# A change to a kernel

A Trainium2 kernel in Tile for eight cores. Each change is traced through the code before it is run; then its result is given, and at the end why.

## The inputs

From the reference program:

~~~python
D_MODEL = 1024
BATCH = 1
SEQ = 1024
DEPTH = 1
GRID_W = 64
MEM_LEN = 256
ML_HEADS = 4
ML_WIDTH = D_MODEL // 2
ML_DIM = ML_WIDTH // ML_HEADS
ML_CHUNK = 128
NA_HEADS = 8
NA_WIDTH = D_MODEL - ML_WIDTH
NA_DIM = NA_WIDTH // NA_HEADS
NA_ROWS = 8
NA_COLS = 16
XA_HEADS = 4
XA_DIM = D_MODEL // XA_HEADS
D_FF = 128 * ((8 * D_MODEL // 3 + 127) // 128)
IN_COLS = 4 * ML_WIDTH + 4 * ML_HEADS + 3 * NA_WIDTH
DN_ALPHA = (2.0 * DEPTH) ** 0.25
DN_BETA = (8.0 * DEPTH) ** -0.25
LN_EPS = 1e-5
kernel_name = "hybrid_mlstm_natten_encoder"
_drawn_inputs = setup_float32
def setup_float32(seed: int = 0) -> dict:
    key = jax.random.key(0)
    ks = jax.random.split(key, 28)
    L = DEPTH
    nrm = lambda k, shape: jax.random.normal(k, shape, jnp.float32)
    fb = jnp.linspace(3.0, 6.0, ML_HEADS, dtype=jnp.float32)
    f_fwd = 4 * ML_WIDTH + ML_HEADS
    f_bwd = 4 * ML_WIDTH + 3 * ML_HEADS
    b_in = 0.02 * nrm(ks[5], (L, IN_COLS))
    b_in = b_in.at[:, f_fwd:f_fwd + ML_HEADS].add(fb).at[:, f_bwd:f_bwd + ML_HEADS].add(fb)
    return {
        'x': nrm(ks[0], (BATCH, SEQ, D_MODEL)),
        'mem': nrm(ks[1], (BATCH, MEM_LEN, D_MODEL)),
        'ln_in_w': 1.0 + 0.02 * nrm(ks[2], (D_MODEL,)),
        'ln_in_b': 0.02 * nrm(ks[3], (D_MODEL,)),
        'w_in': nrm(ks[4], (L, D_MODEL, IN_COLS)) * D_MODEL ** -0.5,
        'b_in': b_in,
        'ml_norm_w': 1.0 + 0.02 * nrm(ks[6], (L, ML_WIDTH)),
        'na_rpb': 0.02 * nrm(ks[7], (L, NA_HEADS, 2 * NA_ROWS - 1, 2 * NA_COLS - 1)),
        'w_mix_out': nrm(ks[8], (L, D_MODEL, D_MODEL)) * (D_MODEL ** -0.5 * DN_BETA),
        'b_mix_out': 0.02 * nrm(ks[9], (L, D_MODEL)),
        'ln1_w': 1.0 + 0.02 * nrm(ks[10], (L, D_MODEL)),
        'ln1_b': 0.02 * nrm(ks[11], (L, D_MODEL)),
        'w_xq': nrm(ks[12], (L, D_MODEL, D_MODEL)) * D_MODEL ** -0.5,
        'w_xkv': nrm(ks[13], (L, D_MODEL, 2 * D_MODEL)) * D_MODEL ** -0.5,
        'w_xo': nrm(ks[14], (L, D_MODEL, D_MODEL)) * (D_MODEL ** -0.5 * DN_BETA),
        'b_xo': 0.02 * nrm(ks[15], (L, D_MODEL)),
        'ln2_w': 1.0 + 0.02 * nrm(ks[16], (L, D_MODEL)),
        'ln2_b': 0.02 * nrm(ks[17], (L, D_MODEL)),
        'w_up': nrm(ks[18], (L, D_MODEL, 2 * D_FF)) * D_MODEL ** -0.5,
        'b_up': 0.02 * nrm(ks[19], (L, 2 * D_FF)),
        'w_dw': nrm(ks[20], (L, 3, 2 * D_FF)) * 3.0 ** -0.5,
        'b_dw': 0.02 * nrm(ks[21], (L, 2 * D_FF)),
        'w_down': nrm(ks[22], (L, D_FF, D_MODEL)) * (D_FF ** -0.5 * DN_BETA),
        'b_down': 0.02 * nrm(ks[23], (L, D_MODEL)),
        'ln3_w': 1.0 + 0.02 * nrm(ks[24], (L, D_MODEL)),
        'ln3_b': 0.02 * nrm(ks[25], (L, D_MODEL)),
    }
def setup_float32(seed=0):
    import zlib
    import numpy as np
    out = dict(_drawn_inputs(seed))
    spreads = {}
    factors = {'ml_norm_w': 21.518,
     'na_rpb': 171.859,
     'b_mix_out': 11.62,
     'ln1_w': 2.793,
     'ln1_b': 2.737,
     'b_xo': 3.286,
     'ln2_w': 2.724,
     'ln2_b': 2.698,
     'b_up': 6.462,
     'b_dw': 6.243,
     'b_down': 13.011,
     'ln3_w': 23.203,
     'ln3_b': 22.851}
    for name, (base, spread) in spreads.items():
        noise = np.random.default_rng([zlib.crc32(name.encode()), seed]).standard_normal(out[name].shape)
        drawn = base * np.exp(spread * noise) if base else spread * noise
        out[name] = jnp.asarray(drawn.astype(out[name].dtype))
    for name, factor in factors.items():
        out[name] = (out[name] * factor).astype(out[name].dtype)
    return out
def setup_inputs():
    return {k: jnp.asarray(v).astype(jnp.bfloat16) for k, v in setup_float32(0).items()}
~~~

## The kernel

This version passes the check below. Parts that the changes do not touch are left out, as marked.

~~~python
from contextlib import ExitStack
import numpy as np
import ml_dtypes
from concourse import mybir, bass
from concourse.libnrt import PhysicalAddress, get_dma_mask_from_physical, logical_to_physical_core_id
A = mybir.AluOpType
AF = mybir.ActivationFunctionType
AX = mybir.AxisListType
BF = mybir.dt.bfloat16
F32 = mybir.dt.float32
GROUPS = [list(range(8))]
ALPHA = 2.0 ** 0.25
EPS = 1e-5
def input_shard_spec():
    ab = ("core_a", "core_b")
    al = ("core_a", "core_b", "hbm")
    return {
        "x": (None, al, None),
        "mem": (None, "hbm", None),
        "ml_norm_w": (None, ab),
        "na_rpb": (None, al, None, None),
        "w_xq": (None, None, ab),
        "w_xo": (None, ab, None),
    }
def kernel(tc, ins, outs):
# ... lines 26 to 29 left out
    hi = np.float32(ALPHA).astype(bf16)
    lo = (np.float64(ALPHA) - hi.astype(np.float64)).astype(bf16)
# ... lines 32 to 44 left out
    fl = np.zeros((128, 128))
# ... lines 46 to 58 left out
    NOSYNC = mybir.DependencyInfo(mybir.DependencyClass.NoSync, mybir.DependencyReason.DATA)
    SYNC = mybir.DependencyInfo(mybir.DependencyClass.Sync, mybir.DependencyReason.DATA)
    with (
# ... lines 62 to 65 left out
        tc.tile_pool(name="dr", bufs=1, space=bass.MemoryType.DRAM) as dr,
    ):
        ET = mybir.EngineType
        es.enter_context(tc.manual_schedule(engines={ET.PE, ET.Pool}))
        mix_stack = es.enter_context(ExitStack())
        mix = mix_stack.enter_context(tc.sbuf_pool(name="mix", bufs=1))
        T = lambda shape, dt, name: mix.tile(shape, dt, name=name)
        S = lambda shape, dt, name: sb.tile(shape, dt, name=name)
        def bank(name):
            return pp.tile([128, 512], F32, name=name, tag="bank")
        def bankb(name):
            return pp.tile([128, 8, 128], BF, name=name, tag="bank")
        def coll(pieces, stream=None, **kw):
            args = {} if stream is None else {"stream": stream}
            with tc.collective(
                replica_groups=GROUPS, shared_outs=[o for o, _ in pieces], sems=len(pieces), **args
            ) as cc:
                incs = []
                for (o, i), r in zip(pieces, cc.sems):
                    incs.append(cc.remote_dma_broadcast_einops(o, i, remote_sem=r, **kw))
                for (o, i), r, inc in zip(pieces, cc.sems, incs):
                    cc.wait_inc(r, inc, acquire=[o])
            return cc
        def chip(arm):
            rank = arm.logical % 8
            base = arm.logical - rank
            return rank, [logical_to_physical_core_id(base + r, arm.node_id_4, trn_type="TRN2") for r in range(8)]
        def to_partner(cc, dst, src):
            for arm in tc.SwitchCoreId([ET.Pool]):
                rank, phys = chip(arm)
                to = PhysicalAddress.from_phys(phys[rank ^ 1], node_id=arm.node_id_4)
                mask = get_dma_mask_from_physical(phys[rank], phys[rank ^ 1])
                cc.remote_dma(dst, src, remote_sem=cc.sems[0], pid=to.pnc, routing_id=to.rid, dma_engine_mask=mask)
                cc.wait_inc(
                    cc.sems[0], bin(get_dma_mask_from_physical(phys[rank ^ 1], phys[rank])).count("1"), acquire=[dst]
                )
# ... lines 102 to 112 left out
        rpd = dr.tile([15, 128], BF, name="rpd")
# ... lines 114 to 117 left out
        win = sb.tile([128, 8, 708], BF, name="win", tag="Aall")
# ... lines 119 to 123 left out
        HCOL = {0: 0, 1: 128, 2: 512, 3: 256}
        NCOL = {0: 384, 1: 448, 2: 640}
        def load_win(n):
            return nc.sync.dma_start(
                out=win[:, :, HCOL[n] : HCOL[n] + 128], in_=wi[:, :, ds(head * 128 + 512 * n, 128)]
            )
# ... lines 130 to 155 left out
        def rstd_of(var_ap, out_ap_, n):
            tmp = rot.tile([128, n], F32, name="rstd_tmp")
            nc.vector.tensor_scalar_add(tmp[:], var_ap, EPS)
            nc.gpsimd.tensor_tensor(out=out_ap_, in0=tmp[:], in1=nhalf[:, 0:n], op=A.pow)
        def ln_stats(quarters):
            st = rot.tile([128, 4, 6], F32, name="ln_st")
            mv = rot.tile([128, 2], F32, name="ln_mv")
            rs = rot.tile([128, 1], F32, name="ln_rs")
            nm = rot.tile([128, 1], F32, name="ln_nm")
            for c, part in enumerate(quarters):
                nc.vector.bn_stats(out=st[:, c, :], in_=part)
            nc.vector.bn_aggr(out=mv[:], in_=st[:, 0 : len(quarters), :])
            rstd_of(mv[:, 1:2], rs[:], 1)
            nc.vector.scalar_tensor_tensor(out=nm[:], in0=mv[:, 0:1], scalar=-1.0, in1=rs[:], op0=A.mult, op1=A.mult)
            return mv, rs, nm
        def layernorm_T(quarters, wcol, bcol, name, mid=None, warm=(0, 0), done=None):
            mv, rs, nm = ln_stats(quarters)
            xn = sb.tile([128, 1024], BF, name="xn_" + name, tag="xn")
# ... lines 174 to 186 left out
            h = sb.tile([128, 8, 128], BF, name="hT_" + name, tag="hTl", bufs=2)
# ... lines 188 to 204 left out
        def keep_warm(n):
            p = bank("warm")
            for _ in range(n):
                nc.tensor.matmul(p[:], lhsT=warm_src[:, 0:128], rhs=warm_src[:], start=True, stop=True)
        THREE = ((0, 512), (512, 768), (768, 1024))
        TWO = ((0, 512), (512, 1024))
        def resid_banks(hT_, bias_row, name, spans=THREE):
            ps = []
            for lo, hi in spans:
                p = bank(f"po_{name}{lo}")
                nc.tensor.matmul(p[:, 0 : hi - lo], lhsT=orow[:], rhs=bias_row[:, lo:hi], start=True, stop=False)
                for kk in range(lo // 128, hi // 128):
                    c0 = 128 * kk - lo
                    for w in (aih, ail):
                        nc.tensor.matmul(p[:, c0 : c0 + 128], lhsT=hT_[:, kk, :], rhs=w, start=False, stop=False)
                ps.append(p[:, 0 : hi - lo])
            return ps
        def resid_quarters(ps):
            return [ps[0][:, 0:256], ps[0][:, 256:512], ps[1], ps[2]]
        def accumulate(ps, terms, stop, spans=THREE):
            for p, (lo, hi) in zip(ps, spans):
                for n, (lhsT, rhs) in enumerate(terms):
                    nc.tensor.matmul(p, lhsT=lhsT, rhs=rhs[:, lo:hi], start=False, stop=(stop and n == len(terms) - 1))
        warm = S([1, 4], F32, "warm")
# ... lines 229 to 231 left out
        def load_vti(xi):
            pvin = bankb("pvin")
            nc.tensor.transpose(pvin[:, 0, 0:16], vin[:, :], idb[0:16, 0:16])
            cp = nc.vector.tensor_copy(out=vti[:], in_=pvin[:, 0, 0:16])
            tc.add_manual_dep(cp.ins, xi.ins.name, NOSYNC, reason="behind the statistics")
# ... lines 237 to 240 left out
        hT = [sb.tile([128, 8, 2, 128], BF, name=f"hTg{a}", tag=f"big{a}") for a in range(4)]
        c0 = coll([(hT[a][:], h0T[:, 2 * a : 2 * a + 2, :]) for a in range(4)], repeat="R p k t -> S p R k t")
        H = lambda r, k: hT[k // 2][:, r, k % 2, :]
        flag = S([128, 1], F32, "flag")
        fl_i = nc.gpsimd.memset(flag[:], 0.0)
        tc.add_manual_dep(fl_i.ins, c0.last_trigger.ins.name, NOSYNC, reason="behind the allgather")
# ... lines 247 to 249 left out
        def later(dma, inst=None):
            tc.add_manual_dep(dma.ins, (inst or fl_i).ins.name, SYNC, reason="behind the allgather")
        later(nc.sync.dma_start(out=btr[0:64], in_=toe))
        later(nc.sync.dma_start(out=btr[64:128], in_=toe))
        later(nc.sync.dma_start(out=cf[:], in_=c_f32[:, :, :]))
        later(nc.sync.dma_start(out=cna[:], in_=c_na[:, :]))
        later(load_win(1))
        later(nc.sync.dma_start(out=selt[:], in_=c_sel[ds(pid, 1), :, :].rearrange("a p n -> (a p) n")))
# ... lines 258 to 262 left out
        later(nc.sync.dma_start(out=vec[32:33, :], in_=ins["ml_norm_w"][:, :]))
        mem = T([128, 1024], BF, "mem")
        later(nc.sync.dma_start(out=mem[:], in_=ins["mem"][0]))
# ... lines 266 to 270 left out
        later(nc.sync.dma_start(out=wxk[:], in_=kv[:, :, ds(head * 256, 256)]))
        later(nc.sync.dma_start(out=wxq[:], in_=ins["w_xq"][0].rearrange("(k p) n -> p k n", p=128)))
        later(nc.sync.dma_start(out=wxv[:], in_=kv[:, :, ds(head * 256 + 1024, 256)]))
        later(nc.sync.dma_start(out=wxo[:], in_=ins["w_xo"][0].rearrange("(k p) n -> p k n", p=128)))
        vecf = S([10, 352], BF, "vecf")
        two = lambda nm: ins[nm][0].rearrange("(s c) -> s c", s=2)[:, ds(pid * 352, 352)]
        later(nc.sync.dma_start(out=vecf[0:2, :], in_=two("b_up")))
        later(nc.sync.dma_start(out=vecf[2:4, :], in_=two("b_dw")))
# ... lines 279 to 281 left out
        rows = {}
# ... lines 283 to 287 left out
        def behind_ln(op):
            tc.add_manual_dep(op.ins, ln_in_end[0].ins.name, NOSYNC, reason="behind the first layer norm")
# ... lines 290 to 332 left out
        oth = ds(4 - half * 4, 4)
        def proj_part(p, c0_, rsel, ks):
            for k in ks:
                nc.tensor.matmul(
                    p[:], lhsT=win[:, k, c0_ : c0_ + 128], rhs=hT[k // 2][:, rsel, k % 2, :], start=(k == 0), stop=(k == 7)
                )
        def proj(c0_, rsel, name):
            p = bank("pj_" + name)
            proj_part(p, c0_, rsel, range(8))
            return p
        p_n = [bank("pj_n0"), bank("pj_n1")]
        def v_part(a):
            for p, base, c0_ in ((pvr, half * 4, 512), (pwr, 4 - half * 4, 640)):
                for i in range(4):
                    for k in (2 * a, 2 * a + 1):
                        nc.tensor.matmul(
                            p(i), lhsT=hT[a][:, ds(base + i, 1), k % 2, :].rearrange("p a t -> p (a t)"),
                            rhs=win[:, k, c0_:708], start=False, stop=(k == 7), skip_group_check=True,
                        )
# ... lines 352 to 383 left out
        def na_max(pr):
            nm = rot.tile([128, 1], F32, name="na_nm")
            nc.vector.tensor_reduce(out=nm[:], in_=npS[pr][:], axis=AX.X, op=A.max, negate=True)
            P = nP[pr] = rot.tile([128, 512], BF, name="na_P")
            sm = rot.tile([128, 1], F32, name="na_sm")
            nc.scalar.activation(P[:], npS.pop(pr)[:], AF.Exp, bias=nm[:], accum_out=sm[:])
            nrc[pr] = sm
        def na_norm(pr):
            rc = rot.tile([128, 1], F32, name="na_rc")
            nc.vector.reciprocal(rc[:], nrc.pop(pr)[:])
            Pn = nPn[pr] = rot.tile([128, 512], BF, name="na_Pn")
            nc.vector.tensor_scalar(out=Pn[:], in0=nP.pop(pr)[:], scalar1=rc[:], scalar2=None, op0=A.mult)
        def na_t(pr):
            pT = bankb("pT")
            Pn = nPn.pop(pr)
            for m in range(4):
                nc.tensor.transpose(pT[:, m, :], Pn[:, 128 * m : 128 * m + 128], idb)
            PT = nPT[pr] = rot.tile([128, 4, 128], BF, name="na_PT")
            nc.scalar.copy(PT[:], pT[:, 0:4, :])
        pOs = {}
        def na_o(pr):
# ... lines 405 to 408 left out
            PT = nPT.pop(pr)
# ... lines 410 to 422 left out
        wf, wb = [], []
        def ml_own(i):
# ... lines 425 to 427 left out
            df = rot.tile([128, 512], BF, name="d_f")
            if i < 3:
                nc.scalar.activation(df[:, c0 + 128 : 512], mb[:, 0, c0 + 128 : 512], AF.Exp, bias=gs[:, i : i + 1], scale=-1.0)
            if i > 0:
                nc.scalar.activation(df[:, 0:c0], mb[:, 1, 0:c0], AF.Exp, bias=gs[:, 4 + i : 5 + i], scale=-1.0)
            tf = T([128, 512], BF, f"w_f{i}")
            tb_ = T([128, 2, 128], BF, f"w_b{i}")
            if i < 3:
                nc.vector.tensor_tensor(out=tf[:, c0 + 128 : 512], in0=pS[:, c0 + 128 : 512], in1=df[:, c0 + 128 : 512], op=A.mult)
            if i > 0:
                nc.vector.tensor_tensor(out=tf[:, 0:c0], in0=pS[:, 0:c0], in1=df[:, 0:c0], op=A.mult)
            nc.vector.tensor_tensor(
                out=tb_[:], in0=pS[:, c0 : c0 + 128].unsqueeze(1).broadcast_to([128, 2, 128]), in1=dd[:, :, i, :], op=A.mult
            )
            wf.append(tf)
            wb.append(tb_)
        for a in range(4):
            if a == 3:
                v_part(a)
            for c in range(2):
                proj_part(p_n[c], 384, slice(4 * c, 4 * c + 4), (2 * a, 2 * a + 1))
            if a < 3:
                v_part(a)
# ... lines 451 to 462 left out
        sp = T([128, 2, 8], F32, "g_sp")
        nc.scalar.activation(sp[:], fx, AF.Softplus, scale=-1.0)
        nc.scalar.activation(warm[:, 3:4], sp[0:1, 0, 0:1], AF.Exp)
        nc.vector.tensor_tensor_scan(
            out=pre[:, 0, 1:9], data0=sp[:, 0, :], data1=z8[:], initial=0.0, op0=A.add, op1=A.add
        )
        nc.vector.tensor_tensor_scan(
            out=pre[:, 1, 0:8][:, ::-1], data0=sp[:, 1, ::-1], data1=z8[:], initial=0.0, op0=A.add, op1=A.add
        )
        for c in range(2):
            cs_ = slice(512 * c, 512 * c + 512)
            nc.scalar.activation(nkT[:, cs_], p_n[c][64:128, :], AF.Identity, bias=bcol[64:128, 3:4])
            nc.vector.tensor_scalar(
                out=nqT[:, cs_], in0=p_n[c][0:64, :], scalar1=bcol[0:64, 3:4], scalar2=0.125, op0=A.add, op1=A.mult
            )
        p_k = bank("pj_k")
        proj_part(p_k, 128, own, range(4))
        pA = bank("pA")
        for d_, tri in ((0, trif), (1, trib)):
            nc.tensor.matmul(pA[:, 8 * d_ : 8 * d_ + 8], lhsT=tri, rhs=sp[:, d_, :], start=True, stop=False)
# ... lines 483 to 486 left out
        nc.vector.tensor_tensor(
            out=g[:].rearrange("p (d b) -> p d b", d=2), in0=pA[:, 0:16].rearrange("p (d b) -> p d b", d=2), in1=igt, op=A.add
        )
        gs = T([128, 16], F32, "gs")
# ... lines 491 to 501 left out
        for d_ in range(2):
            nc.gpsimd.tensor_tensor(
                out=md[:, d_], in0=gs[:, 4 * d_ : 4 * d_ + 4].unsqueeze(2).broadcast_to([128, 4, 128]),
                in1=msk[:, d_, :].unsqueeze(1).broadcast_to([128, 4, 128]), op=A.subtract,
# ... lines 506 to 508 left out
        for j in range(2):
            nc.scalar.copy(vaug[:, 2 * j : 2 * j + 2, 0:128], pvv[j][:, :, 0:128])
        nc.scalar.activation(mkT[:], p_k[:], AF.Identity, bias=bcol[:, 1:2])
        na_s(0)
        pX = bank("pX")
        for n in range(2):
            nc.tensor.transpose(pX[:, 128 * n : 128 * n + 128], xm[:, n : n + 1].broadcast_to([128, 128]), idf)
        pg = [bank("pgb0"), bank("pgb1")]
        for d_ in range(2):
            for i in range(4):
# ... lines 519 to 526 left out
        for d_ in range(2):
            nc.vector.tensor_scalar(
                out=ini[:, d_ : d_ + 1], in0=xb[:, 0:1], scalar1=selt[:, 1 - d_ : 2 - d_], scalar2=0.0, op0=A.mult, op1=A.max
            )
        ninx = T([128, 1], F32, "ninx")
        nc.vector.tensor_scalar(out=ninx[:], in0=xb[:, 1:2], scalar1=0.0, scalar2=-1.0, op0=A.max, op1=A.mult)
        inx = T([128, 1], F32, "inx")
        nc.vector.tensor_tensor(out=inx[:], in0=ini[:, 0:1], in1=ini[:, 1:2], op=A.max)
        ex = T([128, 4], F32, "ex")
        nc.scalar.activation(ex[:], gs[:, 12:16], AF.Exp, bias=ninx[:])
        vx = T([128, 4, 130], BF, "vx")
        nc.gpsimd.tensor_tensor(out=vx[:], in0=vaug[:], in1=ex[:].unsqueeze(2).broadcast_to([128, 4, 130]), op=A.mult)
        na_max(0)
        na_s(1)
        p_q = proj(0, own, "q")
        nc.scalar.activation(mqT[:], p_q[:], AF.Identity, bias=bq[:], scale=dh)
        pko = bankb("pko")
        for b in range(4):
# ... lines 545 to 550 left out
        def diag(d_):
            nc.gpsimd.tensor_tensor(
                out=md[:, d_], in0=md[:, d_], in1=mb[:, d_, :].rearrange("p (a b) -> p a b", a=4), op=A.subtract
            )
            nc.scalar.activation(
                dd[:, d_].rearrange("p a b -> p (a b)"), md[:, d_].rearrange("p a b -> p (a b)"), AF.Exp
            )
# ... lines 558 to 567 left out
        mrow = T([8, 128], F32, "mrow")
        nc.sync.dma_start(out=mrow[:], in_=mb[0:1, :, :].rearrange("o d (b t) -> o (d b) t", b=4))
        ml_own(0)
        ml_own(1)
        qx = T([128, 512], BF, "qx")
        nc.scalar.activation(
            qx[:], mb[:].rearrange("p d t -> p (d t)")[:, ds(512 - half * 512, 512)], AF.Exp, bias=inx[:], scale=-1.0
        )
        nc.vector.tensor_tensor(out=qx[:], in0=qx[:], in1=mqT[:], op=A.mult)
        na_t(0)
        ml_own(2)
        nc.gpsimd.tensor_copy(out=nve[:, :, 1, :], in_=nve[:, :, 0, :])
        nc.gpsimd.tensor_copy(out=nvo[0:64], in_=nve[64:128, 0:7])
        nc.gpsimd.tensor_copy(out=nvo[64:128], in_=nve[0:64, 1:8])
        na_norm(1)
        na_s(2)
        pC = bank("pC")
        for b in range(4):
            nc.tensor.matmul(pC[:, 0:129], lhsT=ko[:, b, :], rhs=vx[:, b, 0:129], start=(b == 0), stop=(b == 3))
        Cs = T([128, 130], BF, "Cs")
        nc.vector.tensor_copy(out=Cs[:, 0:129], in_=pC[:, 0:129])
        to_partner(cc_partner, Cx[:, 0:129], Cs[:, 0:129])
        partner.__exit__(None, None, None)
        flag_c = S([128, 1], F32, "flag_c")
        fl_c = nc.gpsimd.memset(flag_c[:], 0.0)
        wout = T([128, 8, 1024], BF, "wout")
        later(nc.sync.dma_start(out=wout[:], in_=ins["w_mix_out"][0].rearrange("(k p) n -> p k n", p=128)), fl_c)
        wup = S([128, 8, 704], BF, "wup")
        wu = ins["w_up"][0].rearrange("(k p) n -> p k n", p=128)
        later(nc.sync.dma_start(out=wup[:, :, 0:352], in_=wu[:, :, ds(pid * 352, 352)]), fl_c)
        later(nc.sync.dma_start(out=wup[:, :, 352:704], in_=wu[:, :, ds(pid * 352 + 2816, 352)]), fl_c)
        ml_own(3)
        na_max(2)
# ... lines 601 to 604 left out
        th = T([128, 512], BF, "th")
        nc.scalar.activation(th[:], p_o[:], AF.Tanh, bias=hb[:], scale=0.5)
        na_norm(2)
        na_max(3)
        pc = bank("pc")
        nc.tensor.transpose(pc[:, 0:8], mrow[:, :], idf[0:8, 0:8])
        na_t(2)
# ... lines 612 to 616 left out
        nc.vector.tensor_tensor(out=ems[:], in0=pc[:, 0:8].rearrange("p (b a) -> p a b", b=2), in1=ems[:], op=A.subtract)
        nc.scalar.activation(ems[:], ems[:], AF.Exp, scale=-1.0)
        vt = S([128, 33], F32, "vt")
        pvt = bankb("pvt2")
# ... lines 621 to 624 left out
        th1 = T([128, 512], BF, "th1")
        nc.gpsimd.tensor_scalar(out=th1[:], in0=th[:], scalar1=1.0, scalar2=wm[:], op0=A.add, op1=A.mult)
        hm = T([128, 4, 128], F32, "hm")
        st4 = T([128, 4, 6], F32, "st4")
# ... lines 629 to 632 left out
        def ml_acc(tb):
            pc_ = accs[tb] = bank("pacc")
            acc = pc_[:, 0:258].rearrange("p (a b) -> p a b", a=2)
            cs_ = slice(128 * tb, 128 * tb + 128)
            vv = lambda i: vaug[:, i, 0:129]
            kw = dict(stop=False, skip_group_check=True)
            nc.tensor.matmul(acc[:, 0, :], lhsT=wb[tb][:, 0, :], rhs=vv(tb), start=True, **kw)
            nc.tensor.matmul(acc[:, 1, :], lhsT=wb[tb][:, 1, :], rhs=vv(tb), start=False, **kw)
            for i in range(4):
                if i != tb:
                    nc.tensor.matmul(acc[:, 0 if i < tb else 1, :], lhsT=wf[i][:, cs_], rhs=vv(i), start=False, **kw)
        for tb in range(4):
            ml_acc(tb)
# ... lines 646 to 656 left out
        na_max(5)
        A2 = lambda tb: accs[tb][:, 0:258].rearrange("p (a b) -> p a b", a=2)
        dn = T([128, 4, 2], F32, "dn")
        hf = T([128, 4, 128], F32, "hf")
        for tb in range(4):
            nc.vector.scalar_tensor_tensor(
                out=dn[:, tb], in0=A2(tb)[:, :, 128], scalar=-1.0, in1=ems[:, tb, :], op0=A.mult, op1=A.max
            )
        for tb in range(4):
# ... lines 666 to 669 left out
        for tb in range(4):
            nc.vector.scalar_tensor_tensor(
                out=hm[:, tb, :], in0=A2(tb)[:, 1, 0:128], scalar=dn[:, tb, 1:2], in1=hf[:, tb, :], op0=A.mult, op1=A.add
            )
        for tb in range(4):
# ... lines 675 to 690 left out
        def wq_transposed(dt):
            pwt = bankb("pwt")
            for k in range(8):
                nc.tensor.transpose(pwt[:, k, :], wxq[:, k, 128 * dt : 128 * dt + 128], idb)
            nc.scalar.copy(wqT[:, dt], pwt[:])
        kT = T([128, 2, 128], BF, "xkT")
        vT = T([128, 2, 128], BF, "xvT")
        def kvproj(w, p):
            for dt in range(2):
                for k in range(8):
                    nc.tensor.matmul(
                        p[:, 128 * dt : 128 * dt + 128], lhsT=w[:, k, 128 * dt : 128 * dt + 128],
                        rhs=memT[:, k, :], start=(k == 0), stop=(k == 7),
                    )
# ... lines 705 to 709 left out
        for tb in range(4):
            nc.vector.tensor_scalar(
                out=hn[:, tb, :], in0=hm[:, tb, :], scalar1=mv4[:, tb, 0:1], scalar2=rs4[:, tb : tb + 1],
                op0=A.subtract, op1=A.mult,
            )
        wq_transposed(1)
        pk = bank("pk")
        kvproj(wxk, pk)
        nc.vector.tensor_scalar(
            out=kT[:].rearrange("p a b -> p (a b)"), in0=pk[:, 0:256], scalar1=1.0 / 16.0, scalar2=None, op0=A.mult
        )
        pvx = bank("pvx")
        kvproj(wxv, pvx)
        nc.vector.tensor_copy(out=vT[:].rearrange("p a b -> p (a b)"), in_=pvx[:, 0:256])
# ... lines 724 to 729 left out
        nc.vector.tensor_tensor(
            out=send_m[:, own, :], in0=th1[:].rearrange("p (a b) -> p a b", a=4), in1=pH[:, 0:4, :], op=A.mult
        )
        recv_m = T([128, 8, 128], BF, "recv_m")
        recv_n = T([128, 8, 128], BF, "recv_n")
        coll([(recv_m[:], send_m[:])], stream="m", rearrange="R p S f -> S p R f")
        Aall = sb.tile([128, 8, 8, 128], BF, name="Aall", tag="Aall")
        Ball = S([128, 8, 1024], BF, "Ball")
        Ac = T([128, 8, 128], BF, "Ac")
        Bc = T([128, 1024], BF, "Bc")
        def a_half(c):
            p = bank("pa")
            for kk in range(4):
                for dt in range(2):
                    nc.tensor.matmul(
                        p[:, 128 * kk : 128 * kk + 128], lhsT=wqT[:, dt, 4 * c + kk, :], rhs=kT[:, dt, :],
                        start=(dt == 0), stop=(dt == 1),
                    )
            half_ = slice(4 * c, 4 * c + 4)
            dst = Ac[:, half_, :].rearrange("p a b -> p (a b)")
            if c:
                nc.vector.tensor_copy(out=dst, in_=p[:])
            else:
                nc.scalar.copy(dst, p[:])
        na_t(7)
        na_o(6)
        na_o(7)
        coll([(recv_n[:], send_n[:])], stream="n", rearrange="R p S f -> S p R f")
        a_half(0)
        a_half(1)
        coll([(Aall[:], Ac[:])], stream="a", repeat="R p k m -> S p R k m")
        vf = S([128, 3, 10], F32, "vf")
        pvf = bankb("pvf")
        for i in range(3):
            n = 128 if i < 2 else 96
            nc.tensor.transpose(pvf[0:n, i, 0:10], vecf[:, 128 * i : 128 * i + n], idb[0:10, 0:10])
        for i in range(3):
            n = 128 if i < 2 else 96
            nc.vector.tensor_copy(out=vf[0:n, i, :], in_=pvf[0:n, i, 0:10])
        ps = resid_banks(h0T, rows["b_mix_out"], "mix")
        accumulate(
            ps,
            [(recv_m[:, ds(quarter + 2 * h, 1), :].rearrange("p a t -> p (a t)"), wout[:, h, :]) for h in range(4)],
            False,
        )
        yT = T([128, 4, 128], BF, "yT")
        v = recv_n[:].rearrange("p (h a) t -> p h a t", a=2)
        nc.vector.tensor_tensor(out=yT[:], in0=v[:, :, 0, :], in1=v[:, :, 1, :], op=A.add)
        accumulate(ps, [(yT[:, h, :], wout[:, 4 + h, :]) for h in range(4)], True)
        def prepare_b(xi):
            for c in range(2):
                p = bank("pb")
                for dt in range(2):
                    nc.tensor.matmul(
                        p[:], lhsT=vT[:, dt, :], rhs=wxo[:, dt, 512 * c : 512 * c + 512], start=(dt == 0), stop=(dt == 1)
                    )
                if c:
                    nc.vector.tensor_copy(out=Bc[:, 512 * c : 512 * c + 512], in_=p[:])
                else:
                    nc.scalar.copy(Bc[:, 512 * c : 512 * c + 512], p[:])
            coll([(Ball[:], Bc[:])], stream="b", repeat="R p n -> S p R n")
        h1T = layernorm_T(
            resid_quarters(ps), lambda k: vt[:, k : k + 1], lambda k: vt[:, 8 + k : 9 + k], "1", mid=prepare_b, warm=(2, 0)
        )
        flag2 = S([128, 1], F32, "flag2")
        fl2 = nc.gpsimd.memset(flag2[:], 0.0)
        mix_stack.close()
        late = es.enter_context(tc.sbuf_pool(name="late", bufs=1, reuse_waits="tile"))
        T = lambda shape, dt, name: late.tile(shape, dt, name=name)
        wdn = [T([128 if i < 2 else 96, 8, 1024], BF, f"wdn{i}") for i in range(3)]
        wd = ins["w_down"][0].rearrange("(r q) n -> q r n", q=352)
        def load_wdn(i, fl):
            n = 128 if i < 2 else 96
            for c in range(2):
                later(nc.sync.dma_start(
                    out=wdn[i][:, 4 * c : 4 * c + 4], in_=wd[128 * i : 128 * i + n, 4 * c : 4 * c + 4, :]), fl)
        load_wdn(0, fl2)
        w3 = T([128, 1024], BF, "w3")
        b3 = T([128, 1024], BF, "b3")
        PxT = T([128, 8, 128], BF, "PxT")
        pP = {}
        pxh = {}
        E, Px, sm = {}, {}, {}
        def xa_s(hh):
            pxh[hh] = bank("pxs")[:, 0:256]
            for k in range(8):
                nc.tensor.matmul(
                    pxh[hh], lhsT=h1T[:, k, :], rhs=Aall[:, 2 * hh : 2 * hh + 2, k, :], start=(k == 0), stop=(k == 7)
                )
        def xa_exp(hh):
            nm = rot.tile([128, 1], F32, name="xa_nm")
            nc.vector.tensor_reduce(out=nm[:], in_=pxh[hh], axis=AX.X, op=A.max, negate=True)
            sm[hh] = rot.tile([128, 1], F32, name="xa_sm")
            E[hh] = rot.tile([128, 256], BF, name="xa_E")
            nc.scalar.activation(E[hh][:], pxh[hh], AF.Exp, bias=nm[:], accum_out=sm[hh][:])
        def xa_norm(hh):
            nc.vector.reciprocal(sm[hh][:], sm[hh][:])
            Px[hh] = rot.tile([128, 256], BF, name="xa_P")
            nc.vector.tensor_scalar(out=Px[hh][:], in0=E[hh][:], scalar1=sm[hh][:], scalar2=None, op0=A.mult)
        def xa_t(hh):
            pP[hh] = bankb("pP")
            for m in range(2):
                nc.tensor.transpose(pP[hh][:, m, :], Px[hh][:, 128 * m : 128 * m + 128], idb)
        def xa_e(hh):
            src = pP[hh][:, 0:2, :]
            if hh % 2:
                nc.scalar.copy(PxT[:, 2 * hh : 2 * hh + 2, :], src)
            else:
                nc.vector.tensor_copy(out=PxT[:, 2 * hh : 2 * hh + 2, :], in_=src)
        for hh in range(4):
            xa_s(hh)
            xa_exp(hh)
            if hh:
                xa_norm(hh - 1)
        ps = resid_banks(h1T, rows["b_xo"], "xa")
        xa_norm(3)
        for hh in range(4):
            xa_t(hh)
            xa_e(hh)
        for ks in ((0, 4), (4, 8)):
            accumulate(ps, [(PxT[:, k, :], Ball[:, k, :]) for k in range(*ks)], ks[1] == 8)
        h2T = layernorm_T(resid_quarters(ps), lambda k: vt[:, 16 + k : 17 + k], lambda k: vt[:, 24 + k : 25 + k], "2", warm=(8, 5))
        hg = [sb.tile([128, 8, 2, 128], BF, name=f"h2g{a}", tag=f"big{a}") for a in range(4)]
        coll([(hg[a][:], h2T[:, 2 * a : 2 * a + 2, :]) for a in range(4)], stream="h", repeat="R p k t -> S p R k t")
        ps = resid_banks(h2T, rows["b_down"], "dn", TWO)
        flag3 = S([128, 1], F32, "flag3")
        fl3 = nc.gpsimd.memset(flag3[:], 0.0)
        load_wdn(1, fl3)
        load_wdn(2, fl3)
        later(nc.sync.dma_start(out=w3[:], in_=ins["ln3_w"][0:1, :].broadcast_to([128, 1024])), fl3)
        later(nc.sync.dma_start(out=b3[:], in_=ins["ln3_b"][0:1, :].broadcast_to([128, 1024])), fl3)
        hs = {}
        for s in range(2):
            for i in range(3):
                t = T([128, 1026], BF, f"ffn_h{s}{i}")
                nc.gpsimd.memset(t[:, 0:1], 0.0)
                nc.gpsimd.memset(t[:, 1025:1026], 0.0)
                hs[s, i] = t
        nc.scalar.activation(warm[:, 0:1], h2T[0:1, 0, 0:1], AF.Gelu)
        wb1 = T([128, 2, 3], F32, "wb1")
        for s in range(2):
            for i in range(3):
                n = 128 if i < 2 else 96
                nc.vector.tensor_tensor(
                    out=wb1[0:n, s, i : i + 1], in0=vf[0:n, i, 6 + s : 7 + s], in1=vf[0:n, i, s : s + 1], op=A.mult
                )
        nn = lambda i: 128 if i < 2 else 96
        tap = lambda s, i, t: vf[0 : nn(i), i, 4 + 2 * t + s : 5 + 2 * t + s]
        hsrc = lambda s, i, c, t: hs[s, i][0 : nn(i), 512 * c + t : 512 * c + t + 512]
        pu, cva = {}, {}
        ysend = [T([nn(i), 8, 128], BF, f"ysend{i}") for i in range(3)]
        recv_y = [T([nn(i), 8, 128], BF, f"recv_y{i}") for i in range(3)]
        def up_mm(s, i, c, ks):
            if ks[0] == 0:
                pu[s, i, c] = bank("pu")
            n = nn(i)
            c0 = 352 * s + 128 * i
            for k in ks:
                nc.tensor.matmul(
                    pu[s, i, c][0:n, :], lhsT=wup[:, k, c0 : c0 + n], rhs=hg[k // 2][:, 4 * c : 4 * c + 4, k % 2, :],
                    start=(k == 0), stop=(k == 7),
                )
        def evac(s, i, c):
            n = nn(i)
            p = pu.pop((s, i, c))
            nc.scalar.activation(
                hs[s, i][0:n, 1 + 512 * c : 513 + 512 * c], p[0:n, :], AF.Identity, bias=vf[0:n, i, s : s + 1]
            )
            a0 = cva[s, i, c] = late.tile([128, 512], F32, name="cv_a", bufs=8)
            nc.scalar.activation(a0[0:n, :], p[0:n, :], AF.Identity, bias=wb1[0:n, s, i : i + 1], scale=tap(s, i, 1))
        def conv_dve(i, c):
            for t in (0, 2):
                for s in range(2):
                    a0 = cva[s, i, c]
                    nc.vector.scalar_tensor_tensor(
                        out=a0[0 : nn(i), :], in0=hsrc(s, i, c, t), scalar=tap(s, i, t), in1=a0[0 : nn(i), :],
                        op0=A.mult, op1=A.add,
                    )
        def glu(i, c):
            n = nn(i)
            ge = rot.tile([128, 512], BF, name="ffn_ge")
            nc.scalar.activation(ge[0:n, :], cva[0, i, c][0:n, :], AF.Gelu, bias=vf[0:n, i, 2:3])
            nc.vector.scalar_tensor_tensor(
                out=ysend[i][:, 4 * c : 4 * c + 4, :].rearrange("p a b -> p (a b)"), in0=cva[1, i, c][0:n, :],
                scalar=vf[0:n, i, 3:4], in1=ge[0:n, :], op0=A.add, op1=A.mult,
            )
        def send_y(i):
            coll([(recv_y[i][:], ysend[i][:])], stream=f"y{i}", rearrange="R p S f -> S p R f")
        quad = lambda i: [(s, i, c) for c in range(2) for s in range(2)]
        for a in range(4):
            for q in quad(0):
                up_mm(*q, (2 * a, 2 * a + 1))
        for q in quad(0):
            evac(*q)
        for q in quad(1)[:2]:
            up_mm(*q, range(8))
        conv_dve(0, 0)
        for q in quad(1)[2:]:
            up_mm(*q, range(8))
        evac(*quad(1)[0])
        evac(*quad(1)[1])
        conv_dve(0, 1)
        glu(0, 0)
        glu(0, 1)
        send_y(0)
        for q in quad(2)[:2]:
            up_mm(*q, range(8))
        evac(*quad(1)[2])
        evac(*quad(1)[3])
        conv_dve(1, 0)
        conv_dve(1, 1)
        for q in quad(2)[2:]:
            up_mm(*q, range(8))
        for q in quad(2)[:2]:
            evac(*q)
        glu(1, 0)
        for q in quad(2)[2:]:
            evac(*q)
        glu(1, 1)
        send_y(1)
        og = sb.tile([128, 8, 1024], BF, name="og", tag="Aall")
        nc.gpsimd.memset(og[:], 0.0)
        for c in range(2):
            conv_dve(2, c)
            glu(2, c)
        send_y(2)
        for i in range(3):
            accumulate(ps, [(recv_y[i][:, r, :], wdn[i][:, r, :]) for r in range(8)], i == 2, TWO)
        mv, rs, nm = ln_stats(ps)
        xn3 = T([128, 512], BF, "xn3")
        ob = T([128, 1024], BF, "ob")
        t0 = T([128, 512], F32, "ln3_t")
        cols = [slice(256 * q, 256 * q + 256) for q in range(4)]
        halves = [slice(0, 512), slice(512, 1024)]
        nc.vector.scalar_tensor_tensor(
            out=t0[:], in0=ps[0], scalar=mv[:, 0:1], in1=w3[:, 0:512], op0=A.subtract, op1=A.mult
        )
        for q in range(2):
            nc.scalar.activation(xn3[:, cols[q]], ps[1][:, cols[q]], AF.Identity, bias=nm[:], scale=rs[:])
        for q in range(2):
            nc.vector.scalar_tensor_tensor(
                out=ob[:, cols[q]], in0=t0[:, cols[q]], scalar=rs[:], in1=b3[:, cols[q]], op0=A.mult, op1=A.add
            )
        for q in range(2):
            nc.vector.tensor_tensor(out=xn3[:, cols[q]], in0=xn3[:, cols[q]], in1=w3[:, cols[2 + q]], op=A.mult)
            nc.vector.tensor_tensor(out=ob[:, cols[2 + q]], in0=xn3[:, cols[q]], in1=b3[:, cols[2 + q]], op=A.add)
        flow = [(0, 1, 4, cols[0]), (1, 4, 8, cols[0]), (2, 1, 4, cols[1]), (3, 4, 8, cols[1]),
                (4, 1, 4, halves[1]), (5, 4, 8, cols[2]), (6, 4, 8, cols[3])]
        with tc.collective(replica_groups=GROUPS, shared_outs=[og[:]], sems=7, stream="o") as cc:
            for arm in tc.SwitchCoreId([ET.Pool]):
                rank, phys = chip(arm)
                mask = [get_dma_mask_from_physical(p, phys[0]) for p in phys]
                to = PhysicalAddress.from_phys(phys[0], node_id=arm.node_id_4)
                if rank == 0:
                    cc.wait_entry_barrier(synchronizes=[og[:]])
                for n, lo, hi, q in flow:
                    if lo <= rank < hi:
                        cc.remote_dma(
                            og[:, rank, q], ob[:, q], remote_sem=cc.sems[n],
                            pid=to.pnc, routing_id=to.rid, dma_engine_mask=mask[rank],
                        )
                    if rank == 0:
                        cc.wait_inc(
                            cc.sems[n], sum(bin(m).count("1") for m in mask[lo:hi]), acquire=[og[:, lo:hi, q]]
                        )
        ov = out_ap.rearrange("(r p) n -> p r n", p=128)
        for q in halves:
            nc.scalar.dma_start(out=ov[:, 0, q], in_=ob[:, q])
        for n, lo, hi, q in flow:
            nc.sync.dma_start(out=ov[:, lo:hi, q], in_=og[:, lo:hi, q])
~~~

## The check

Each version is built for the chip and then run in the instruction-level simulator with its race detector on. The run must end, and the outputs must be finite and agree with the reference within bounds. A version can fail by a data race, a semaphore race, a deadlock, NaN or inf, wrong values, a read of memory that it has not written, or a refusal by the build. The simulator fills memory that was never written with NaN and refuses most reads of bytes that still belong to an earlier tile. Tile gives a tile its slot at its first write; tiles of one tag take their slots in the order in which the code first writes them, while other ready work may be reordered; a deadlock over slots is found when the kernel is built.

## Change 1, to the kernel above

~~~diff
--- before.py
+++ after.py
@@ -766,6 +766,13 @@
         for i in range(3):
             n = 128 if i < 2 else 96
             nc.vector.tensor_copy(out=vf[0:n, i, :], in_=pvf[0:n, i, 0:10])
+        vpx = S([128, 2, 5], F32, "vpx")
+        for s in range(2):
+            nc.gpsimd.tensor_copy(out=vpx[64 * s : 64 * s + 64, 0, :], in_=vf[0:64, 2, s::2])
+            for c in range(2):
+                nc.gpsimd.tensor_copy(
+                    out=vpx[64 * c + 32 * s : 64 * c + 32 * s + 32, 1, :], in_=vf[64:96, 2, s::2]
+                )
         ps = resid_banks(h0T, rows["b_mix_out"], "mix")
         accumulate(
             ps,
@@ -793,16 +800,29 @@
         )
         flag2 = S([128, 1], F32, "flag2")
         fl2 = nc.gpsimd.memset(flag2[:], 0.0)
+        wpx = S([128, 8, 192], BF, "wpx")
+        for n, lo, hi in ((0, 256, 320), (128, 320, 352)):
+            nc.gpsimd.tensor_copy(
+                out=wpx[:, :, n : n + 2 * (hi - lo)].rearrange("p k (s c) -> p k s c", s=2),
+                in_=wup[:].rearrange("p k (s c) -> p k s c", s=2)[:, :, :, lo:hi],
+            )
         mix_stack.close()
         late = es.enter_context(tc.sbuf_pool(name="late", bufs=1, reuse_waits="tile"))
         T = lambda shape, dt, name: late.tile(shape, dt, name=name)
-        wdn = [T([128 if i < 2 else 96, 8, 1024], BF, f"wdn{i}") for i in range(3)]
+        wdn = [T([128, 8 if i < 2 else 6, 1024], BF, f"wdn{i}") for i in range(3)]
         wd = ins["w_down"][0].rearrange("(r q) n -> q r n", q=352)
         def load_wdn(i, fl):
-            n = 128 if i < 2 else 96
+            if i < 2:
+                for c in range(2):
+                    later(nc.sync.dma_start(
+                        out=wdn[i][:, 4 * c : 4 * c + 4], in_=wd[128 * i : 128 * i + 128, 4 * c : 4 * c + 4, :]), fl)
+                return
             for c in range(2):
+                later(nc.sync.dma_start(out=wdn[2][0:96, 3 * c : 3 * c + 3], in_=wd[256:352, 3 * c : 3 * c + 3, :]), fl)
+            for j in range(2):
                 later(nc.sync.dma_start(
-                    out=wdn[i][:, 4 * c : 4 * c + 4], in_=wd[128 * i : 128 * i + n, 4 * c : 4 * c + 4, :]), fl)
+                    out=wdn[2][96:128, 3 * j : 3 * j + 3],
+                    in_=wd[256:352, 6 + j, :].rearrange("(b q) n -> q b n", q=32)), fl)
         load_wdn(0, fl2)
         w3 = T([128, 1024], BF, "w3")
         b3 = T([128, 1024], BF, "b3")
@@ -854,107 +874,146 @@
         ps = resid_banks(h2T, rows["b_down"], "dn", TWO)
         flag3 = S([128, 1], F32, "flag3")
         fl3 = nc.gpsimd.memset(flag3[:], 0.0)
+        load_wdn(2, fl3)
         load_wdn(1, fl3)
-        load_wdn(2, fl3)
         later(nc.sync.dma_start(out=w3[:], in_=ins["ln3_w"][0:1, :].broadcast_to([128, 1024])), fl3)
         later(nc.sync.dma_start(out=b3[:], in_=ins["ln3_b"][0:1, :].broadcast_to([128, 1024])), fl3)
-        hs = {}
+        hs = {(s, i): T([128, 1026], BF, f"ffn_h{s}{i}") for s in range(2) for i in range(2)}
+        hp = T([128, 1026], BF, "ffn_hp")
+        hx = T([128, 514], BF, "ffn_hx")
+        for t in (*hs.values(), hp):
+            nc.gpsimd.memset(t[:, 0:1], 0.0)
+            nc.gpsimd.memset(t[:, 1025:1026], 0.0)
+        nc.gpsimd.memset(hx[0:64, 0:1], 0.0)
+        nc.gpsimd.memset(hx[64:128, 513:514], 0.0)
+        og = sb.tile([128, 8, 1024], BF, name="og", tag="Aall")
+        nc.gpsimd.memset(og[:], 0.0)
+        nc.scalar.activation(warm[:, 0:1], h2T[0:1, 0, 0:1], AF.Gelu)
+        par = {}
         for s in range(2):
-            for i in range(3):
-                t = T([128, 1026], BF, f"ffn_h{s}{i}")
-                nc.gpsimd.memset(t[:, 0:1], 0.0)
-                nc.gpsimd.memset(t[:, 1025:1026], 0.0)
-                hs[s, i] = t
-        nc.scalar.activation(warm[:, 0:1], h2T[0:1, 0, 0:1], AF.Gelu)
-        wb1 = T([128, 2, 3], F32, "wb1")
-        for s in range(2):
-            for i in range(3):
-                n = 128 if i < 2 else 96
-                nc.vector.tensor_tensor(
-                    out=wb1[0:n, s, i : i + 1], in0=vf[0:n, i, 6 + s : 7 + s], in1=vf[0:n, i, s : s + 1], op=A.mult
-                )
-        nn = lambda i: 128 if i < 2 else 96
-        tap = lambda s, i, t: vf[0 : nn(i), i, 4 + 2 * t + s : 5 + 2 * t + s]
-        hsrc = lambda s, i, c, t: hs[s, i][0 : nn(i), 512 * c + t : 512 * c + t + 512]
+            for i in range(2):
+                par[s, i] = vf[:, i, s::2]
+        par["p"], par["x"] = vpx[:, 0, :], vpx[:, 1, :]
+        wb1 = T([128, 6], F32, "wb1")
+        wb = {}
+        for n, (key, v) in enumerate(par.items()):
+            wb[key] = wb1[:, n : n + 1]
+            nc.vector.scalar_tensor_tensor(
+                out=wb[key], in0=v[:, 3:4], scalar=v[:, 0:1], in1=v[:, 1:2], op0=A.mult, op1=A.add
+            )
         pu, cva = {}, {}
-        ysend = [T([nn(i), 8, 128], BF, f"ysend{i}") for i in range(3)]
-        recv_y = [T([nn(i), 8, 128], BF, f"recv_y{i}") for i in range(3)]
-        def up_mm(s, i, c, ks):
+        ysend = [T([128 if i < 2 else 96, 8, 128], BF, f"ysend{i}") for i in range(3)]
+        recv_y = [T([128, 8, 128], BF, f"recv_y{i}") for i in range(3)]
+        def up_mm(key, c, ks):
             if ks[0] == 0:
-                pu[s, i, c] = bank("pu")
-            n = nn(i)
-            c0 = 352 * s + 128 * i
+                pu[key, c] = bank("pu")
             for k in ks:
-                nc.tensor.matmul(
-                    pu[s, i, c][0:n, :], lhsT=wup[:, k, c0 : c0 + n], rhs=hg[k // 2][:, 4 * c : 4 * c + 4, k % 2, :],
-                    start=(k == 0), stop=(k == 7),
-                )
-        def evac(s, i, c):
-            n = nn(i)
-            p = pu.pop((s, i, c))
-            nc.scalar.activation(
-                hs[s, i][0:n, 1 + 512 * c : 513 + 512 * c], p[0:n, :], AF.Identity, bias=vf[0:n, i, s : s + 1]
-            )
-            a0 = cva[s, i, c] = late.tile([128, 512], F32, name="cv_a", bufs=8)
-            nc.scalar.activation(a0[0:n, :], p[0:n, :], AF.Identity, bias=wb1[0:n, s, i : i + 1], scale=tap(s, i, 1))
-        def conv_dve(i, c):
-            for t in (0, 2):
-                for s in range(2):
-                    a0 = cva[s, i, c]
+                if key == "p":
+                    w = wpx[:, k, 0:128]
+                elif key == "x":
+                    w = wpx[:, k, 128:192]
+                else:
+                    w = wup[:, k, 352 * key[0] + 128 * key[1] : 352 * key[0] + 128 * key[1] + 128]
+                tok = lambda c: hg[k // 2][:, 4 * c : 4 * c + 4, k % 2, :]
+                if key == "x":
+                    for cc in range(2):
+                        nc.tensor.matmul(
+                            pu[key, c][64 * cc : 64 * cc + 64, :], lhsT=w, rhs=tok(cc), start=(k == 0), stop=(k == 7)
+                        )
+                else:
+                    nc.tensor.matmul(pu[key, c][:], lhsT=w, rhs=tok(c), start=(k == 0), stop=(k == 7))
+        def pad(key):
+            return hp if key == "p" else hx if key == "x" else hs[key]
+        def evac(key, c):
+            p = pu.pop((key, c))
+            nc.scalar.activation(pad(key)[:, 1 + 512 * c : 513 + 512 * c], p[:], AF.Identity, bias=par[key][:, 0:1])
+            a0 = cva[key, c] = late.tile([128, 512], F32, name="cv_a", bufs=8)
+            nc.scalar.activation(a0[:], p[:], AF.Identity, bias=wb[key], scale=par[key][:, 3:4])
+        def conv(keys, c, taps=(0, 2)):
+            for t in taps:
+                for key in keys:
+                    a0 = cva[key, c]
                     nc.vector.scalar_tensor_tensor(
-                        out=a0[0 : nn(i), :], in0=hsrc(s, i, c, t), scalar=tap(s, i, t), in1=a0[0 : nn(i), :],
-                        op0=A.mult, op1=A.add,
+                        out=a0[:], in0=pad(key)[:, 512 * c + t : 512 * c + t + 512], scalar=par[key][:, 2 + t : 3 + t],
+                        in1=a0[:], op0=A.mult, op1=A.add,
                     )
-        def glu(i, c):
-            n = nn(i)
+        def gate(i, c, g, u, rows, eng):
             ge = rot.tile([128, 512], BF, name="ffn_ge")
-            nc.scalar.activation(ge[0:n, :], cva[0, i, c][0:n, :], AF.Gelu, bias=vf[0:n, i, 2:3])
-            nc.vector.scalar_tensor_tensor(
-                out=ysend[i][:, 4 * c : 4 * c + 4, :].rearrange("p a b -> p (a b)"), in0=cva[1, i, c][0:n, :],
-                scalar=vf[0:n, i, 3:4], in1=ge[0:n, :], op0=A.add, op1=A.mult,
-            )
+            (gk, gc, gr), (uk, uc, ur) = g, u
+            nc.scalar.activation(ge[ur, :], cva[gk, gc][gr, :], AF.Gelu)
+            eng.tensor_tensor(
+                out=ysend[i][rows, 4 * c : 4 * c + 4, :].rearrange("p a b -> p (a b)"), in0=cva[uk, uc][ur, :],
+                in1=ge[ur, :], op=A.mult,
+            )
+        sl = slice
+        def glu(i, c, eng=nc.gpsimd):
+            gate(i, c, ((0, i), c, sl(0, 128)), ((1, i), c, sl(0, 128)), sl(0, 128), eng)
+        def glu_p(c, eng=nc.gpsimd):
+            gate(2, c, ("p", c, sl(0, 64)), ("p", c, sl(64, 128)), sl(0, 64), eng)
+        def glu_x(c, eng=nc.gpsimd):
+            gate(2, c, ("x", 0, sl(64 * c, 64 * c + 32)), ("x", 0, sl(64 * c + 32, 64 * c + 64)), sl(64, 96), eng)
         def send_y(i):
-            coll([(recv_y[i][:], ysend[i][:])], stream=f"y{i}", rearrange="R p S f -> S p R f")
-        quad = lambda i: [(s, i, c) for c in range(2) for s in range(2)]
+            n = 128 if i < 2 else 96
+            coll([(recv_y[i][0:n], ysend[i][:])], stream=f"y{i}", rearrange="R p S f -> S p R f")
+        both = lambda i: [(0, i), (1, i)]
+        quad = lambda i: [((s, i), c) for c in range(2) for s in range(2)]
+        order = tc.manual_schedule(engines={ET.Activation, ET.DVE})
+        order.__enter__()
         for a in range(4):
-            for q in quad(0):
+            for q in quad(0)[:3]:
                 up_mm(*q, (2 * a, 2 * a + 1))
-        for q in quad(0):
+        for q in quad(0)[:2]:
             evac(*q)
-        for q in quad(1)[:2]:
-            up_mm(*q, range(8))
-        conv_dve(0, 0)
-        for q in quad(1)[2:]:
-            up_mm(*q, range(8))
-        evac(*quad(1)[0])
-        evac(*quad(1)[1])
-        conv_dve(0, 1)
+        up_mm(*quad(0)[3], range(8))
+        conv(both(0), 0, (0,))
+        evac(*quad(0)[2])
+        evac(*quad(0)[3])
+        conv(both(0), 0, (2,))
         glu(0, 0)
+        up_mm("p", 0, range(8))
+        evac("p", 0)
+        conv(both(0), 1)
         glu(0, 1)
         send_y(0)
-        for q in quad(2)[:2]:
-            up_mm(*q, range(8))
+        up_mm("p", 1, range(8))
+        evac("p", 1)
+        conv(["p"], 0)
+        glu_p(0)
+        up_mm("x", 0, range(8))
+        evac("x", 0)
+        conv(["p"], 1)
+        glu_p(1)
+        nc.vector.tensor_copy(out=hx[0:64, 513:514], in_=hx[64:128, 1:2])
+        nc.vector.tensor_copy(out=hx[64:128, 0:1], in_=hx[0:64, 512:513])
+        conv(["x"], 0)
+        up_mm(*quad(1)[0], range(8))
+        evac(*quad(1)[0])
+        glu_x(0)
+        glu_x(1)
+        send_y(2)
+        conv([(0, 1)], 0, (0,))
+        up_mm(*quad(1)[1], range(8))
+        evac(*quad(1)[1])
+        conv([(1, 1)], 0, (0,))
+        up_mm(*quad(1)[2], range(8))
         evac(*quad(1)[2])
+        conv([(0, 1)], 0, (2,))
+        conv([(0, 1)], 1)
+        up_mm(*quad(1)[3], range(8))
         evac(*quad(1)[3])
-        conv_dve(1, 0)
-        conv_dve(1, 1)
-        for q in quad(2)[2:]:
-            up_mm(*q, range(8))
-        for q in quad(2)[:2]:
-            evac(*q)
+        conv([(1, 1)], 0, (2,))
         glu(1, 0)
-        for q in quad(2)[2:]:
-            evac(*q)
-        glu(1, 1)
+        conv([(1, 1)], 1)
+        for j in range(2):
+            for b in range(3):
+                nc.gpsimd.tensor_copy(
+                    out=recv_y[2][96:128, 3 * j + b, :], in_=recv_y[2][32 * b : 32 * b + 32, 6 + j, :]
+                )
+        glu(1, 1, nc.vector)
         send_y(1)
-        og = sb.tile([128, 8, 1024], BF, name="og", tag="Aall")
-        nc.gpsimd.memset(og[:], 0.0)
-        for c in range(2):
-            conv_dve(2, c)
-            glu(2, c)
-        send_y(2)
-        for i in range(3):
-            accumulate(ps, [(recv_y[i][:, r, :], wdn[i][:, r, :]) for r in range(8)], i == 2, TWO)
+        order.__exit__(None, None, None)
+        for i, n in ((0, 8), (2, 6), (1, 8)):
+            accumulate(ps, [(recv_y[i][:, r, :], wdn[i][:, r, :]) for r in range(n)], i == 1, TWO)
         mv, rs, nm = ln_stats(ps)
         xn3 = T([128, 512], BF, "xn3")
         ob = T([128, 1024], BF, "ob")
~~~

### Trace

1. The hunks in order.
   - Hunk 1 adds `vpx` [128,2,5] F32 in `sb`: six Pool copies from `vf`.
   - Hunk 2 adds `wpx` [128,8,192] BF in `sb` (3072 bytes a partition), two Pool copies from `wup`. `wdn[2]` becomes [128,6,1024], and `load_wdn(2)` fills rows 96:128 from ranks 6 and 7.
   - Hunk 3, loads and pads: `load_wdn(2)` precedes `load_wdn(1)`; six `hs` become four plus `hp` and `hx` [128,514]; the `og` memset (tag "Aall") moves up.
   - Hunk 3, parameters: `par`, `wb1` [128,6] and `wb` fold `b_dw` into the centre-tap bias.
   - Hunk 3, work: `up_mm`, `evac`, `conv` and the gates are keyed; "x" puts two token halves in one bank; gates mostly run on Pool; ACT and DVE get a manual order; sends run 0, 2, 1; six Pool copies fold ranks 6 and 7 into `recv_y[2]`; `accumulate` runs 0, 2, 1.

2. Parameter columns. `vecf` rows 0:2 hold b_up and 2:4 hold b_dw; the old `tap` puts weight t of side s at 4+2t+s. So `vf[:, i, s::2]` gives five columns: b_up, b_dw, w0, w1, w2. `scale=par[key][:, 3:4]` is w1, and `2 + t` gives w0 at t=0 and w2 at t=2. `wb` is w1·b_up + b_dw. Is b_dw lost, since `gate` has no bias? It enters once through `evac`'s second activation, for both the gate and the up side. The arithmetic is the old one.

3. Are all bytes of `vpx` and `wb1` written before use? Slot 0 gets rows 0:64 (s=0) and 64:128 (s=1). Slot 1 starts at 64c+32s = 0, 32, 64, 96, 32 rows each. Sources are `vf[0:64, 2]` and `vf[64:96, 2]`, inside the 96 rows that the i=2 copy fills. `par` has six keys, matching six columns of `wb1`. The unwritten `vf[96:128, 2]` is no longer touched.

4. `wpx`. For (0,256,320) the output slice is 0:128, split 2×64; for (128,320,352) it is 128:192, split 2×32. Key "p" therefore holds gate channels 256..319 on partitions 0:64 and up channels on 64:128, as `vpx` slot 0 does. Key "x" yields 32 gate then 32 up rows per token half, matching 64c+32s. The copies read `wup`, whose DMAs depend on `fl_c`, an earlier Pool memset, so Pool waits for nothing behind itself. The rebound `wb` replaces the list used by `ml_acc`, but all `ml_acc` calls were traced earlier.

5. The "x" bank. At k=0 both `pu["x",0][0:64]` and `[64:128]` get `start=True` before either group closes. Does the second clear the first's bits? The Trainium skill's PSUM page makes the zero region bank × written quadrants, and groups in different quadrants of one bank independent. Halves 0 and 1 own quadrants {0,1} and {2,3}; k=1..7 accumulate correctly. Both use the full K=128, so no two row tiles are involved; different column tiles may share a bank. A group check that looked only at banks could object, as `skip_group_check` is not passed; no printed line shows such a check firing for disjoint partitions.

6. Halos. `evac("x", 0)` writes columns 1..512. Zeros stand at `hx[0:64, 0]` and `hx[64:128, 513]`. The DVE copies give `hx[0:64, 513]` token 512 and `hx[64:128, 0]` token 511. Tap 2 reads columns 2..513, all written. For `hs`, `conv(both(0), 0, (0,))` reads columns 0..511, covered by the memset and c=0; tap 2 reaches 513, written by evac c=1, traced before it. Key "p" convolves c=0 after `evac("p", 1)`. For pair 1, (0,1) tap 2 follows `quad(1)[2]`, and (1,1) tap 2 follows `quad(1)[3]`. No conv precedes its halo.

7. Gates. `glu_p(c)`: Gelu reads `cva` 0:64 and writes `ge` 64:128; Pool reads `cva` and `ge` at 64:128 and writes `ysend[2][0:64]`. `glu_x(0)` goes 0:32 → `ge[32:64]` → rows 64:96; `glu_x(1)` goes 64:96 → `ge[96:128]`. Inputs share a start, and all are SBUF, legal for Pool, which may not touch PSUM. Partition-shifted Pool operands also occur in `nvo[0:64]` from `nve[64:128]`. Token half c lands in columns 4c..4c+3, and all 96 rows of `ysend[2]` are filled before `send_y(2)`.

8. Slots and the ACT/DVE order. The `cv_a` first writes number 11: four of quad 0, p0, p1, x, four of quad 1. With eight slots, the ninth (`quad(1)[1]`) needs the first released by `glu(0, 0)`, and the eleventh needs the third, released by `glu(0, 1)`; both are traced earlier. Live `pu` banks peak at three or four beside the two of `ps`. Pool stops at `send_y(0)` for remote data; could ACT wait behind it in a circle? Every core sends 0 from work traced earlier, then 2, then 1, with identical order. ACT waiting for a `ge` slot depends only on an earlier Pool gate. No reversed edge appears.

9. Fold. Core 6+j, channel 256+32b+q arrives at row 32b+q, slot 6+j. The copy moves it to row 96+q, slot 3j+b: j=0,b=0 to slot 0, j=0,b=2 to slot 2, j=1,b=2 to slot 5. `wdn[2][96:128, 3j:3j+3]` takes `(b q) n -> q b n`, the same index; rows 0:96 take ranks 0..5. Six K=128 terms cover all 8×96 rows. Does the copy race with arriving data? It follows `wait_inc(..., acquire=[o])` on Pool, and the collective writes only `recv_y[2][0:96]`. The DRAM side carries the rearrangement, so the DMA steps partitions only in dim 0. `i == 1` closes both `ps` groups last.

10. `og`. Its slot needs the PE reads of `Aall` in `xa_s`, all before the `h` collective. Remote writes still wait for the entry barrier of the collective with `shared_outs=[og[:]]`, opened after the memset.

11. Space. Before padding, `sb` grows by 3072 + 40 bytes; in `late`, `wdn[2]` drops 4096, the pads drop 12312 − 11288 = 1024, and `wb1` stays at 24. The peak with `mix` open cannot be formed, because allocations are left out.

12. Weighing. Every new index map closes, and no read precedes its writer. The riskiest new access is the folded `recv_y[2][96:128]`, closed by the `acquire=[o]` wait ahead of the Pool copies and the matching `wdn[2]` rearrangement. Residual doubts are a refusal over the two open groups in the "x" bank or over the 3 KiB of `wpx`. The version is expected to pass.

Verdict before the run: it passes the check (chance of passing: 79 in 100).

### Result

The version passed the check.

## Why change 1 passed

A near version read memory that it had not written, or went out of bounds:

~~~text
concourse.bass_interp.WorkerFailure: Worker process crashed during simulation: 1 (exit code 1), 2 (exit code 1), 3 (exit code 1), 4 (exit code 1), 5 (exit code 1), 6 (exit code 1), 7 (exit code 1), 8 (exit code 1)
Worker 1 raised RuntimeError: Attempt to read data for sbuf tensor ffn_h00_2388 (id: 216) accessed memory that's potentially conflicting with
- mkT_447 (line 72, id: 70)
(The other workers' errors are in this exception's `raised`, and on stderr.)
~~~

From that version to this one (the hunks that bear on the fault; 4 others are left out):

~~~diff
--- before.py
+++ after.py
@@ -928,6 +930,6 @@
             a0 = cva[key, c] = late.tile([128, 512], F32, name="cv_a", bufs=8)
             nc.scalar.activation(a0[:], p[:], AF.Identity, bias=wb[key], scale=par[key][:, 3:4])
-        def conv_dve(keys, c):
-            for t in (0, 2):
+        def conv(keys, c, taps=(0, 2)):
+            for t in taps:
                 for key in keys:
                     a0 = cva[key, c]
@@ -962,36 +966,43 @@
             evac(*q)
         up_mm(*quad(0)[3], range(8))
-        conv_dve(both(0), 0)
+        conv(both(0), 0, (0,))
         evac(*quad(0)[2])
         evac(*quad(0)[3])
+        conv(both(0), 0, (2,))
         glu(0, 0)
-        conv_dve(both(0), 1)
+        up_mm("p", 0, range(8))
+        evac("p", 0)
+        conv(both(0), 1)
         glu(0, 1)
         send_y(0)
-        for c in range(2):
-            up_mm("p", c, range(8))
-            evac("p", c)
+        up_mm("p", 1, range(8))
+        evac("p", 1)
+        conv(["p"], 0)
+        glu_p(0)
         up_mm("x", 0, range(8))
         evac("x", 0)
-        nc.gpsimd.tensor_copy(out=hx[0:64, 513:514], in_=hx[64:128, 1:2])
-        nc.gpsimd.tensor_copy(out=hx[64:128, 0:1], in_=hx[0:64, 512:513])
-        for c in range(2):
-            conv_dve(["p"], c)
-            glu_p(c)
-        conv_dve(["x"], 0)
+        conv(["p"], 1)
+        glu_p(1)
+        nc.vector.tensor_copy(out=hx[0:64, 513:514], in_=hx[64:128, 1:2])
+        nc.vector.tensor_copy(out=hx[64:128, 0:1], in_=hx[0:64, 512:513])
+        conv(["x"], 0)
+        up_mm(*quad(1)[0], range(8))
+        evac(*quad(1)[0])
         glu_x(0)
         glu_x(1)
         send_y(2)
-        for q in quad(1)[:2]:
-            up_mm(*q, range(8))
-            evac(*q)
-        conv_dve(both(1), 0)
+        conv([(0, 1)], 0, (0,))
+        up_mm(*quad(1)[1], range(8))
+        evac(*quad(1)[1])
+        conv([(1, 1)], 0, (0,))
+        up_mm(*quad(1)[2], range(8))
+        evac(*quad(1)[2])
+        conv([(0, 1)], 0, (2,))
+        conv([(0, 1)], 1)
+        up_mm(*quad(1)[3], range(8))
+        evac(*quad(1)[3])
+        conv([(1, 1)], 0, (2,))
         glu(1, 0)
-        for q in quad(1)[2:]:
-            up_mm(*q, range(8))
-            evac(*q)
-        conv_dve(both(1), 1)
-        glu(1, 1)
-        send_y(1)
+        conv([(1, 1)], 1)
         for j in range(2):
             for b in range(3):
~~~

The weakest place is the right halo of the first token half. `evac(key, 0)` writes columns 1..512 of a pad and `evac(key, 1)` writes 513..1024. Tap 2 at c=0 reads columns 2..513, so it needs one column that only the second evac writes. This version splits the taps: `conv(both(0), 0, (0,))` reads columns 0..511, then `evac(*quad(0)[2])` and `evac(*quad(0)[3])` run, and only then `conv(both(0), 0, (2,))`.

The near version wrote `conv_dve(both(0), 0)`, with both taps, ahead of those two evacs. Traced before its writer, the tap-2 read gets no dependency on it, and column 513 of `ffn_h00` still held earlier bytes. The message names that tile and `mkT_447`, likely from the closed `mix` pool whose space `late` reuses; it gives no column, so 513 comes from the code. Pair 1 had the same order in the near version, with `conv_dve(both(1), 0)` before the `quad(1)[2:]` evacs (not run that far). Here `conv([(0, 1)], 0, (2,))` follows `evac(*quad(1)[2])`, and `conv([(1, 1)], 0, (2,))` follows `evac(*quad(1)[3])`.

The original kernel evacuated both halves of a pair before its first convolution. The deciding rule is the code's trace order together with the check's refusal of bytes still held by an earlier tile.

On a chip. No chip run of this version is shown, and a pass in the simulator leaves that open.

The trace in hindsight. The forecast was right. Step 6 decided it: it counted tap 2 to column 513 and placed each c=0 tap after the evac that writes it. Step 8 is false in "Pool stops at `send_y(0)` for remote data": `coll` calls `cc.wait_inc` without blocking, which executes nothing and holds no engine; later accesses to `recv_y[0]` wait. Its slot count holds: 11 first writes over 8 slots. Step 9 shares the error in placing that wait "on Pool"; its close stands because the Pool copies read the acquired `recv_y[2][0:96]` and so wait themselves. Step 3's "no longer touched" is off: the old code bounded every access to `vf[:, 2]` by 96 rows, so it never touched `vf[96:128, 2]` either. The pass settles, for build and simulator, the two open groups in the "x" bank (step 5) and the space of `wpx`, whose total step 11 left unformed because allocations are left out.

To carry over. When a convolution over a padded buffer is moved ahead of the write of the next token half, compute each tap's last column and check that its writer is traced first; here one tap needed a single column from the later half.
